# A change to a kernel

A Trainium2 kernel in Tile. Each change is traced through the code before it is run; then its result is given, and at the end why.

## The inputs

From the reference program:

~~~python
D_MODEL = 1024
BATCH = 1
SEQ = 512
DEPTH = 2
DEC_BATCH = 8
DEC_SEQ = 1
PAST_LEN = 1024
PAGE_SIZE = 128
N_A_LAYERS = DEPTH // 2
N_B_LAYERS = DEPTH - N_A_LAYERS
D_PLE = 256
EPS = 1e-6
D_RNN = (5 * D_MODEL) // 4
N_RG_BLOCKS = 16
RG_BLOCK = D_RNN // N_RG_BLOCKS
RG_CONV_W = 4
RG_C = 8.0
D_FF = 3 * D_MODEL
FFN_CONV_W = 3
HEAD_DIM = 64
N_HEADS = D_MODEL // HEAD_DIM
N_KV_HEADS = 2
HPG = N_HEADS // N_KV_HEADS
L_CMP = 32
D_CMP = 16
CMP_HIDDEN = 2 * HEAD_DIM
L_SLC = 64
N_SEL = 16
WINDOW = 512
Q_BLOCK = 128
ROPE_THETA = 10000.0
NEG = -1e30
kernel_name = 'hawk_nsa_yoco_decoder_step'
~~~

The reference program's inputs, by name, type and shape:

~~~text
x_prompt: float32 [1, 512, 1024]
x_sample: float32 [8, 1, 1024]
p_prompt: float32 [2, 1, 512, 256]
p_sample: float32 [2, 8, 1, 256]
cache_cmp_kv: float32 [80, 128, 2, 2, 64]
cache_slc_kv: float32 [80, 128, 2, 2, 64]
cache_win_kv: float32 [8, 512, 2, 2, 64]
state_rg_conv: float32 [1, 8, 3, 1280]
state_rg_h: float32 [1, 8, 1280]
state_ffn_conv: float32 [2, 8, 2, 6144]
page_table: int32 [8, 8]
g_mix: float32 [2, 1024]
g_ffn: float32 [2, 1024]
g_ple: float32 [2, 1024]
g_final: float32 [1024]
rg_w_in: float32 [1, 1024, 2560]
rg_conv_w: float32 [1, 4, 1280]
rg_conv_b: float32 [1, 1280]
rg_w_a: float32 [1, 16, 80, 80]
rg_b_a: float32 [1, 16, 80]
rg_w_x: float32 [1, 16, 80, 80]
rg_b_x: float32 [1, 16, 80]
rg_lambda: float32 [1, 1280]
rg_w_out: float32 [1, 1280, 1024]
g_kv: float32 [1024]
w_kv: float32 [1024, 768]
cmp_pos: float32 [32, 2, 64]
cmp_w1: float32 [2, 2048, 128]
cmp_b1: float32 [2, 128]
cmp_w2: float32 [2, 128, 64]
attn_w_qg: float32 [1, 1024, 1072]
attn_w_o: float32 [1, 1024, 1024]
ffn_w_up: float32 [2, 1024, 6144]
ffn_conv_w: float32 [2, 3, 6144]
ffn_conv_b: float32 [2, 6144]
ffn_w_down: float32 [2, 3072, 1024]
ple_w_in: float32 [2, 256, 1024]
ple_w_gate: float32 [2, 1024, 1024]
~~~

## The kernel

This version passes the check below. Parts that the changes do not touch are left out, as marked.

~~~python
from contextlib import ExitStack
import numpy as np
import concourse.bass as bass
import concourse.tile as tile
from concourse import mybir
from concourse._compat import with_exitstack
F32 = mybir.dt.float32
F32R = mybir.dt.float32r
BF = mybir.dt.bfloat16
I32 = mybir.dt.int32
AF = mybir.ActivationFunctionType
OP = mybir.AluOpType
# ... lines 13 to 15 left out
NP = 512
NS = 8
NT = NP + NS
HN = NT // 2
# ... lines 20 to 58 left out
VECS = (("g_mix", 16), ("g_ffn", 16), ("g_ple", 16), ("g_final", 8), ("g_kv", 8), ("rg_conv_w", 40),
# ... lines 60 to 66 left out
def pack(inputs):
# ... lines 68 to 72 left out
    for m in range(10):
        ks = gate_tiles(m)
        lo, hi = m * 128, m * 128 + 128
        for gi, n in enumerate(("rg_w_a", "rg_w_x")):
            for ki, k in enumerate(ks):
                o = GOFF[m] + (gi * len(ks) + ki) * 128
                for b in range(lo // 80, (hi - 1) // 80 + 1):
                    c0, c1 = max(lo, b * 80), min(hi, b * 80 + 80)
                    p0, p1 = max(k * 128, b * 80), min(k * 128 + 128, b * 80 + 80)
                    if p0 < p1:
                        gates[p0 - k * 128:p1 - k * 128, o + c0 - lo:o + c1 - lo] = \
                            a[n][0, b, p0 - b * 80:p1 - b * 80, c0 - b * 80:c1 - b * 80]
# ... lines 85 to 94 left out
def kernel_body(ctx: ExitStack, tc: tile.TileContext, I, O):
# ... lines 96 to 99 left out
    PP = scope.enter_context(tc.tile_pool(name="ps", bufs=1, space=PSUM))
# ... lines 101 to 107 left out
    def MM():
        return PP.tile([128, 2, 512], F32, name="mm", tag="mm", bufs=pbuf["mm"])
    def TR():
        return PP.tile([128, 512], F32, name="tr", tag="tr", bufs=pbuf["tr"])
# ... lines 112 to 119 left out
    def split(src, hi, lo, hi_eng=None, lo_eng=None):
        if hi_eng is None or hi_eng is act:
            act.activation(hi, src, AF.Copy)
# ... lines 123 to 125 left out
    def splits(*items):
        for src, hi, lo in items:
            act.activation(hi, src, AF.Copy)
# ... lines 129 to 149 left out
    def x_block(tb):
        rows = 128 if tb < 4 else NS
        for q in range(0, 8, 4):
            ps = TR()
# ... lines 154 to 159 left out
    def V(name, i=0):
        c = voff[name] + i
        return vec[:, c:c + 1]
# ... lines 163 to 183 left out
    class Stream:
# ... lines 185 to 189 left out
        def add(self, load, cols, views):
            c = len(self.chunks)
            self.chunks.append((load, cols))
            for q, v in enumerate(views):
                self.units.append((c, v, q == len(views) - 1))
# ... lines 195 to 229 left out
    def add_cols(w, K, c0, n):
        wv = w.rearrange("(k p) n -> p k n", p=128)
        def load(raw):
            sp.dma_start(k3(raw[:, :K * 256], K), wv[:, :, c0 + n * 128:c0 + n * 128 + 256])
        ws.add(load, K * 256, [
            (lambda raw, q=q: (k3(raw[:, :K * 256], K)[:, :, q * 128:(q + 1) * 128], K, 128)) for q in range(2)])
    def add_dense(w, K, c0, N):
        for n in range(0, N, 2):
            add_cols(w, K, c0, n)
# ... lines 239 to 275 left out
    def ffn_order():
        o = []
        for c in range(3):
            for jj in range(8):
                o.append(("up", 8 * c + jj))
                if c and jj == 0:
                    o.append(("down", c - 1))
        o.append(("down", 2))
        return o
    def emit_k(ps, h, l, ki, xh, xl, first, last, m=128):
        seq = ((h, xh), (h, xl), (l, xh))
        for q, (w, xx) in enumerate(seq):
            for hf in range(2):
                pe.matmul(ps[:m, hf, 0:HN], w[:, ki, :m], xx[:, hf * HN:(hf + 1) * HN],
                          start=first and q == 0, stop=last and q == 2)
    def dense(N, K, rhs, post, kouter=1, parts=1, m=128, n0=0, mid=None, at=None):
        n = n0
        while n < N:
            g = min(kouter if n == n0 else 1, N - n)
            us = [[ws.take() for _ in range(parts)] for _ in range(g)]
            pss = [MM() for _ in range(g)]
            kk = K // parts
            for k in range(K):
                for a in range(g):
                    h, l = us[a][k // kk][1]
                    emit_k(pss[a], h, l, k % kk, rhs[k][0], rhs[k][1], k == 0, k == K - 1, m)
                if at is not None and k in at:
                    at[k]()
            if mid is not None:
                mid()
            for a in range(g):
                for u, _ in us[a]:
                    ws.done(u)
                post(n + a, pss[a])
            ws.ahead()
            n += g
    class Norm:
# ... lines 313 to 322 left out
        def rstd(self):
            acc = self.acc[:, :NT]
            ps = TR()
            for c in range(5):
                c0 = c * 128 if c < 4 else NT - 128
                pe.matmul(ps[:, 2 * c:2 * c + 2], acc[:, c0:c0 + 128], onesf, start=True, stop=True)
# ... lines 329 to 344 left out
        def bcast(self, y, c0=120):
            r = T()
            ps = TR()
# ... lines 348 to 350 left out
            ps = TR()
            pe.transpose(ps[:, 0:128], y[:, 4:5].to_broadcast([128, 128]), ident)
            act.copy(r[:, NP:NT], ps[:, c0:c0 + NS])
# ... lines 354 to 356 left out
    def make_xg(xj, g):
        h, l = T(F32R), T(F32R)
        act.activation(h[:, :NT], xj, AF.Copy, scale=g)
# ... lines 360 to 396 left out
    def xg_part(j, c0, c1, eng):
        h, l = (t[:, c0:c1] for t in xg[j])
        act.activation(h, x[:, j, c0:c1], AF.Copy, scale=V("g_mix", j))
        if eng is dve:
            dve.scalar_tensor_tensor(l, x[:, j, c0:c1], V("g_mix", j), f32(h), op0=OP.mult, op1=OP.subtract)
        else:
            tm = T()[:, c0:c1]
            eng.tensor_mul(tm, x[:, j, c0:c1], V("g_mix", j).to_broadcast([128, c1 - c0]))
            eng.tensor_sub(l, tm, f32(h))
    with tc.manual_schedule():
# ... lines 407 to 440 left out
        dense(1, 8, xg, lambda n, ps: xps.append(ps))
        dense(2, 8, xg, lambda n, ps: xps.append(ps), n0=1)
        ws.stop = 3
        dense(3, 8, xg, lambda n, ps: xps.append(ps), n0=2, at={1: lambda: rst.append(nm.bcast(y, 0))})
# ... lines 445 to 478 left out
    def post_xr(m, ps):
        xr, xc = T(), T()
        pool.memset(xr[:, 0:3], 0.0)
        evac_scaled(xr[:, 3:3 + NT], ps, rstd)
        act.activation(xc[:, :NT], xr[:, 3:3 + NT], AF.Identity, scale=V("rg_conv_w", 30 + m), bias=V("rg_conv_b", m))
        pool.tensor_copy(st_c[:, :, m], xr[:, NP:NP + 11])
        xq.append((m, xr, xc))
        if m:
            conv_xr()
    def conv_xr():
        m, xr, xc = xq.pop(0)
        for d in (1, 2, 3):
            dve.scalar_tensor_tensor(xc[:, :NP], xr[:, 3 - d:3 - d + NP], V("rg_conv_w", (3 - d) * 10 + m),
                                     xc[:, :NP], op0=OP.mult, op1=OP.add)
        pool.tensor_add(xc[:, NP:NT], xc[:, NP:NT], pre[:, m, :])
        h, l = T(F32R), T(F32R)
        split(xc[:, :NT], h[:, :NT], l[:, :NT])
# ... lines 496 to 503 left out
    def gates(m):
# ... lines 505 to 507 left out
        pr, pi = MM(), MM()
        for gi, ps in enumerate((pr, pi)):
# ... lines 510 to 513 left out
        act.activation(halves(r[:, :NT]), pr[:, :, 0:HN], AF.Sigmoid, bias=V("rg_b_a", m))
        act.activation(halves(i[:, :NT]), pi[:, :, 0:HN], AF.Sigmoid, bias=V("rg_b_x", m))
        xc = T()
        pool.tensor_add(xc[:, :NT], f32(xcs[m][0][:, :NT]), f32(xcs[m][1][:, :NT]))
        pool.tensor_mul(i[:, :NT], i[:, :NT], xc[:, :NT])
        rr[m], xi[m] = r, i
        ws.ahead()
    def decay(m):
        r = rr[m][:, :NT]
        ae = aa[m] = T()
        act.activation(ae[:, :NT], r, AF.Exp, scale=rgs[:, 1, m:m + 1])
        act.activation(r, r, AF.Tanh, scale=rgs[:, 0, m:m + 1])
# ... lines 526 to 556 left out
    SLOTS = ["e0 e1 r0 e2 r1 e3 r2", "e4 r3 e5 r4 e6 r5", "e7 r6 e8 r7 e9 r8 r9",
             "s0 s1 d0 s2 d1 s3 d2 c0 s4 d3 c1 s5 d4 c2", "s6 d5 c3 s7 d6 c4 s8 s9 d7 c5 g0 g1 g2 g3",
# ... lines 559 to 576 left out
    def state_rows(stash, nr, dst):
        w = nr * 10
        ps = TR()
# ... lines 580 to 593 left out
    def ple_in(t):
        ph, pl = [T(F32R) for _ in range(2)], [T(F32R) for _ in range(2)]
        for a in range(2):
            for col, blocks in ((0, [(t[q // 2][:, (q % 2) * 256 + a * 128:(q % 2) * 256 + (a + 1) * 128], 128)
                                     for q in range(4)]),
                                (NP, [(t[2][:NS, a * 128:(a + 1) * 128], NS)])):
                ps = TR()
# ... lines 601 to 606 left out
    def pin_units(pt):
        res = []
        for g in range(2):
            u, (h, l) = ws.take()
            for n in range(4):
                ps = MM()
# ... lines 613 to 617 left out
                res.append(t)
# ... lines 619 to 622 left out
    def into_x(gname, goff, nm, out):
        def post(n, ps):
            xn = x[:, n, :]
            dve.tensor_add(halves(xn), halves(xn), ps[:, :, 0:HN])
            if nm is not None:
                out.append(make_xg(xn, V(gname, goff + n)))
# ... lines 629 to 641 left out
    def ffn(i, xg, rstd, pv, nm, xgn):
# ... lines 643 to 645 left out
        def half(j, ps):
# ... lines 647 to 650 left out
            act.activation(t[:, :NT], up[:, 2:2 + NT], AF.Identity, scale=V("ffn_conv_w", 144 * i + 96 + j), bias=V("ffn_conv_b", 48 * i + j))
            for d in (1, 2):
                dve.scalar_tensor_tensor(t[:, :NP], up[:, 2 - d:2 - d + NP], V("ffn_conv_w", 144 * i + (2 - d) * 48 + j),
# ... lines 654 to 666 left out
        for kind, v in ffn_order():
# ... lines 668 to 672 left out
            else:
# ... lines 674 to 680 left out
                if last:
                    pins.append(pin_units(ple_in(pl)))
                dense(8, 8, rhs, p, n0=4)
        return st
    def ffn_state_out(i, st):
        for q0, n in ((0, 4), (4, 1)):
            ps = TR()
# ... lines 688 to 701 left out
    def ple(i, xg, rstd, pin, after, n0=0, N=8):
# ... lines 703 to 732 left out
    def after0(n):
        xgk.append(make_xg(x[:, n, :], V("g_kv", n)))
# ... lines 735 to 749 left out
    ps = TR()
# ... lines 751 to 757 left out
    act.activation(poshl[:, :, :, 0], posf, AF.Copy)
# ... lines 759 to 763 left out
    def cmp_bias():
        ps = TR()
# ... lines 766 to 773 left out
    def cmp_bias_t(brow):
        ps = TR()
# ... lines 776 to 778 left out
        for j in range(2):
            dve.scalar_tensor_tensor(bias[:, j, 2:3], bias[:, j, 0:1], V("cmp_b1", j), bias[:, j, 1:2],
# ... lines 781 to 784 left out
    def rope(src):
        ps = MM()
        rot = T()
        for hf in range(2):
            pe.matmul(ps[:, hf, 0:HN], rmat, src[:, hf * HN:(hf + 1) * HN], start=True, stop=True)
# ... lines 790 to 798 left out
    def kv_rows(tb):
        ps, t = TR(), T()
        c0 = tb * 128
        for q in range(4):
            pe.transpose(ps[:, q * 128:(q + 1) * 128], kv[2 + q][:, c0:c0 + 128], ident)
        act.copy(t[:, 0:512], ps)
        for q, name in enumerate(("slc_kv_prompt", "win_kv_prompt")):
            sp.dma_start(O[name][0, c0:c0 + 128].rearrange("t j g d -> t (j g d)"), t[:, q * 256:(q + 1) * 256])
# ... lines 807 to 809 left out
    def kv_rows_sample():
        ps = TR()
# ... lines 812 to 819 left out
    def cmp_rows(tb):
        ps, t = TR(), T()
        c0, rows = (tb * 128, 128) if tb < 4 else (NP, NS)
        for q in range(2):
            pe.transpose(ps[:rows, q * 128:(q + 1) * 128], kv[q][:, c0:c0 + rows], ident)
        dve.tensor_copy(t[:rows, 0:256], ps[:rows, 0:256])
        dst = (O["cmp_kv_prompt"][0, c0:c0 + 128].rearrange("t j g d -> t (j g d)") if tb < 4
# ... lines 827 to 838 left out
    NB = 6
# ... lines 840 to 844 left out
    def s1_rows(gr, j, q):
        raw = raws[gr, q]
        for g in range(2):
            t = T()
            (act.copy if g else dve.tensor_copy)(k3(t[:, 0:512], 8), raw[:, :, j, g * 64:(g + 1) * 64])
            gts.setdefault((gr, j), []).append(t)
# ... lines 851 to 861 left out
    def s1_t(gr, j, i):
        h, l = W(), W()
        hv_, lv_ = (q[:, 0:128 * NB].rearrange("p (t q b) -> p t q b", t=2, b=NB) for q in (h, l))
        for b0, n in ((0, 4), (4, 2)):
# ... lines 866 to 868 left out
            ps = TR()
# ... lines 870 to 876 left out
    def s1_m(gr, j, i):
        if j == 0 and i == 0:
            hps[gr] = MM()
        ps = hps[gr][:, j, 0:NH]
        h, l = fls.pop((gr, j, i))
        for n, (t, off) in enumerate(((0, 0), (0, 1), (1, 0), (1, 1))):
            wh, wl = w1(j, off * 8 + t * 4 + i)
            c0 = t * 64 * NB + off * NB
            xh, xl = h[:, c0:c0 + NH], l[:, c0:c0 + NH]
# ... lines 886 to 895 left out
    def s1_out(gr):
# ... lines 897 to 900 left out
        ps = MM()
# ... lines 902 to 962 left out
    with tc.manual_schedule():
# ... lines 964 to 967 left out
        dense(2, 8, xgk, post_kv, kouter=2,
              at={4: root_k, 5: lambda: w1_split(0, 0, 2), 6: seq(bcast_k, lambda: w1_split(0, 2, 4))})
        scope.close()
        PP = scope.enter_context(tc.tile_pool(name="ps", bufs=1, space=PSUM))
        pbuf = dict(mm=2, tr=4)
        s1_raw(0, 0)
        dense(3, 8, xgk, post_kv, n0=2, at={3: lambda: rope_kv(2), 4: lambda: w1_split(1, 0, 2)})
        dense(4, 8, xgk, post_kv, n0=3, at={3: lambda: rope_kv(4), 4: lambda: w1_split(1, 2, 4)})
# ... lines 976 to 981 left out
        dense(6, 8, xgk, post_kv, n0=5, at={4: lambda: s1_t(*steps[0]), 6: lambda: s1_t(*steps[1])})
# ... lines 983 to 990 left out
        for n in range(len(steps)):
# ... lines 992 to 1000 left out
            elif n == 4:
                kv_rows_sample()
            elif n < 10:
# ... lines 1004 to 1006 left out
            if 15 <= n < 23:
                j = n - 15
                xgm.append(make_xg(x[:, j, :], V("g_mix", 8 + j)))
# ... lines 1010 to 1016 left out
        PP = scope.enter_context(tc.tile_pool(name="ps", bufs=1, space=PSUM))
        pbuf = dict(mm=3, tr=2)
        dense(1, 8, xgm, post_g, m=48, at={4: lambda: s1_out(2)})
# ... lines 1020 to 1029 left out
    def gate_t():
        ps = TR()
# ... lines 1032 to 1044 left out
    def qstack(src, e):
        t = T(F32R)
        a, o = slice(e * 64, (e + 1) * 64), slice((1 - e) * 64, (2 - e) * 64)
        act.activation(t[a, :NP], src[a, :NP], AF.Copy)
# ... lines 1049 to 1051 left out
    def cmp_quad(qd):
        g = qd // 2
        ps = TR()
# ... lines 1055 to 1076 left out
    def cmp_t(qd, pr):
        pt = TR()
# ... lines 1079 to 1088 left out
    def post_q(n, ps):
# ... lines 1090 to 1093 left out
        if n == 6:
            for q in range(6):
                qpt.append(W() if q < 4 else T(F32R))
# ... lines 1097 to 1111 left out
    def kstack(g, br, part=None):
        s = kv[2 + 2 * br][g * 64:(g + 1) * 64, :NP]
        own, oth = (slice(q * 64, (q + 1) * 64) for q in (g, 1 - g))
        if not part:
# ... lines 1116 to 1118 left out
            act.activation(h[own, :NP], s, AF.Copy)
            dve.tensor_sub(l[own, :NP], s, f32(h[own, :NP]))
        h, l = kst[br, g]
        if part != 0:
            act.activation(h[oth, :NP], s, AF.Copy)
# ... lines 1124 to 1134 left out
    def sample_k(b):
# ... lines 1136 to 1139 left out
        pss = []
        for q in range(3):
            ps = TR()
# ... lines 1143 to 1151 left out
        prev.append((kh, kl, wh, wl))
# ... lines 1153 to 1188 left out
    def sample_i():
        ps = TR()
# ... lines 1191 to 1206 left out
    def ptiles(src, n, dg):
        res = []
        for q in range(n // 4):
            ps = TR()
# ... lines 1211 to 1218 left out
    def sample_p(part):
        if part == 0:
            ps = TR()
# ... lines 1222 to 1240 left out
    def sample_v(n, part):
# ... lines 1242 to 1247 left out
        ps = TR()
# ... lines 1249 to 1257 left out
        later.append(out)
# ... lines 1259 to 1263 left out
    def sample_o():
        ps = TR()
# ... lines 1266 to 1279 left out
    def scores(h, i):
# ... lines 1281 to 1283 left out
        if i < 2:
            ps = TR() if h < 2 else SC()
# ... lines 1286 to 1295 left out
        else:
            pss = [SC(), SC()]
            for br in range(2):
                for q in range(2):
                    pe.matmul(pss[br][:, 0:n], l, kst[br, g][q][:, 0:n], start=q == 0, stop=False)
                pe.matmul(pss[br][:, i * 128:n], idb, mdb, start=False, stop=True)
            P_[h, i] = [q[:, 0:n] for q in pss], None
# ... lines 1303 to 1342 left out
    def transp(h, i, br):
        p = P_[h, i][0]
        ps = TP[br] = TR()
# ... lines 1346 to 1352 left out
        ps = TP.pop(br)
# ... lines 1354 to 1403 left out
    def wo_split(q):
# ... lines 1405 to 1408 left out
        wo.append((h, l))
# ... lines 1410 to 1417 left out
    def wo_mm(a, js):
        while len(wps) <= a:
            wps.append([SC() if 2 * len(wps) + hf < 3 else TR() for hf in range(2)])
        for j in js:
            h, l = wo[2 * a + j // 4]
            for q, (w, xx) in enumerate(((h, 0), (h, 1), (l, 0))):
                for hf in range(2):
                    pe.matmul(wps[a][hf][:, 0:HN], w[:, j % 4, :], OT[j][xx][:, hf * HN:(hf + 1) * HN],
                              start=j == 0 and q == 0, stop=j == 7 and q == 2)
    def attend(k):
# ... lines 1428 to 1476 left out
        elif WK <= k < WK + 6:
# ... lines 1478 to 1487 left out
        elif k == VS[-1] + 2:
            sample_o()
    dense(7, 8, xgm, post_q)
    def post_q7(n, ps):
# ... lines 1492 to 1494 left out
        act.activation(qst[7][0][:, :NP], t[:, :NP], AF.Copy)
# ... lines 1496 to 1498 left out
    with tc.manual_schedule():
        scope.close()
        PP = scope.enter_context(tc.tile_pool(name="ps", bufs=1, space=PSUM))
        pbuf = dict(mm=2, tr=3, o=1)
        dense(8, 8, xgm, post_q7, n0=7, at={2: lambda: after_q(6), 4: lambda: sample_k(0)})
# ... lines 1504 to 1511 left out
        PP = scope.enter_context(tc.tile_pool(name="ps", bufs=1, space=PSUM))
# ... lines 1513 to 1515 left out
        ps = cmp_quad(3)
# ... lines 1517 to 1542 left out
                qs_[b - 3] = qstack(qr[0], b - 3)
        qrh = qrl = prev = None
        ps_n = TR()
        mm3(ps_n[:, 0:8], qah[:, 0:128], qal[:, 0:128], knh, knl, True, True)
        qah = qal = None
        qpt.clear()
        maskb = cst[:, CMB:CMB + 8]
        sl, pw = W(F32), T()
        for q in range(2):
            dve.tensor_tensor(sl[:, q * 512:(q + 1) * 512].rearrange("p (r k e) -> p r k e", r=4, e=8),
                              ps_sl[q].rearrange("p (r k e) -> p r k e", k=16, e=8),
                              mk[:, 2, :].unsqueeze(1).unsqueeze(3).to_broadcast([128, 4, 16, 8]), op=OP.add)
        dve.tensor_reduce(col(11), ps_w, AX.X, OP.max, negate=True)
        act.activation(pw[:, 0:512], ps_w, AF.Exp, bias=col(11), accum_out=col(12))
        attend(-1)
        for n in range(3):
            v_load(n)
        dve.tensor_mul(mk[:, 3, 0:8], ps_n[:, 0:8], maskb)
        dve.tensor_reduce(col(5), mk[:, 3, 0:8], AX.X, OP.add)
        dve.tensor_reduce(col(6), sl[:, 0:1024], AX.X, OP.max)
        dve.tensor_tensor(col(6), col(6), col(5), op=OP.max)
        dve.tensor_scalar(col(7), col(6), -1.0, None, op0=OP.mult)
        act.activation(sl[:, 0:1024], sl[:, 0:1024], AF.Exp, bias=col(7), accum_out=col(8))
        act.activation(col(9), col(5), AF.Exp, bias=col(7))
        dve.reciprocal(col(13), col(12))
        dve.tensor_mul(col(13), col(13), g128[:, 2:3])
        dve.tensor_scalar(dgs[:, 128:256], ident, col(13), None, op0=OP.mult)
        attend(0)
        dve.tensor_add(col(8), col(8), col(9))
        dve.reciprocal(col(10), col(8))
        dve.tensor_mul(col(10), col(10), g128[:, 1:2])
        dve.tensor_scalar(dgs[:, 0:128], ident, col(10), None, op0=OP.mult)
        dve.tensor_mul(col(9), col(9), col(10))
        dve.tensor_scalar(pn[:, 0:8], maskb, col(9), None, op0=OP.mult)
        ps_sl = ps_w = ps_c = None
        for u in range(1, NU + 6):
            attend(u)
        nm, xgn = Norm(), []
        for a in range(3):
            wo_mm(a, (7,))
        for a in range(3):
            for hf in range(2):
                xc = x[:, a, hf * HN:(hf + 1) * HN]
                dve.tensor_add(xc, xc, wps[a][hf][:, 0:HN])
        ws.ahead()
        for a in range(3):
            xgn.append(make_xg(x[:, a, :], V("g_ffn", 8 + a)))
            nm.add(x[:, a, :])
        wps.clear()
        wo.clear()
    scope.close()
    PP = scope.enter_context(tc.tile_pool(name="ps", bufs=1, space=PSUM))
    pbuf = dict(mm=3, tr=2)
    pvf = ffn_state(1)
    dense(8, 8, OT, into_x("g_ffn", 8, nm, xgn), n0=3)
    OT = None
    rstd = nm.full()
    nm, xgp = Norm(), []
    st = ffn(1, xgn, rstd, pvf, nm, xgp)
    rstd = nm.full()
    ffn_state_out(1, st)
    nmf = Norm()
    yw, ys, fin = {}, [], {}
    hcols = [(0, 256), (256, NT)]
    def after1(n):
        nmf.add(x[:, n, :])
        fin[n] = T()
        act.activation(fin[n][:, :NT], x[:, n, :], AF.Copy, scale=V("g_final", n))
        if n:
            final_t(n - 1)
    def final_t(n, halves_=(0, 1)):
        if not yw:
            for h in range(2):
                for q in range(2):
                    yw[h, q] = W(F32)
            ys.extend([T(), T()])
        t = fin[n]
        q, a = n // 4, slice((n % 4) * 128, (n % 4 + 1) * 128)
        ps = TR()
        for h in halves_:
# ... lines 1623 to 1629 stand in the diff
        if 1 in halves_:
# ... lines 1631 to 1637 stand in the diff
        for k in range(8):
            for q, (w, xx) in enumerate(((h, xgp[k][0]), (h, xgp[k][1]), (l, xgp[k][0]))):
                pe.matmul(ps[:, hf, 0:c1 - c0], w[:, k, :], xx[:, c0:c1], start=k == 0 and q == 0, stop=k == 7 and q == 2)
            if at is not None and k in at:
                at[k]()
    def last_post(n, ps, hf):
        c0, c1 = hcols[hf]
        if n not in zq:
            zq[n], sqs[n], fin[n] = T(), T(), T()
        z, xc = zq[n][:, c0:c1], x[:, n, c0:c1]
        dve.tensor_mul(z, ps[:, hf, 0:c1 - c0], rstd[:, c0:c1])
        act.activation(z, z, AF.Sigmoid)
# ... lines 1650 to 1661 stand in the diff
                      start=n == 6 and q == 0, stop=n == 7 and q == 1 + hf)
    def last_root(hf):
        return nmf.root(k3(ones_ps[hf][:, 0:4 + 2 * hf], 2 + hf)[:, :, 0])
    def last_out(y, hf):
        for q in range(2):
            for t in range(2):
                v = k3(yw[hf, q], 2)[:, t, :]
                if t:
                    act.activation(v, v, AF.Copy, scale=y[:, t:t + 1])
                else:
                    dve.tensor_scalar(v, v, y[:, t:t + 1], None, op0=OP.mult)
            sp.dma_start(O["y_prompt"][0, hf * 256:(hf + 1) * 256, q * 512:(q + 1) * 512].rearrange("(t p) c -> p t c", p=128),
                         k3(yw[hf, q], 2))
    with tc.manual_schedule():
        us = [ws.take() for _ in range(2)]
        pss = [MM() for _ in range(2)]
        ple_tail(5, after1)
        last_mm(us[0], pss[0], 0)
# ... lines 1680 to 1693 stand in the diff
        for q in range(2):
            t = ys[q][:, 0:512]
            dve.tensor_scalar(t, t, y[:, 2:3], None, op0=OP.mult)
            sp.dma_start(O["y_sample"].rearrange("b t d -> (b t) d")[:, q * 512:(q + 1) * 512], t[120:128, :])
_INS = ['x_prompt', 'x_sample', 'p_prompt', 'p_sample', 'cache_cmp_kv', 'cache_slc_kv', 'cache_win_kv',
        'state_rg_conv', 'state_rg_h', 'state_ffn_conv', 'page_table', 'g_mix', 'g_ffn', 'g_ple', 'g_final',
        'rg_w_in', 'rg_conv_w', 'rg_conv_b', 'rg_w_a', 'rg_b_a', 'rg_w_x', 'rg_b_x', 'rg_lambda', 'rg_w_out',
        'g_kv', 'w_kv', 'cmp_pos', 'cmp_w1', 'cmp_b1', 'cmp_w2', 'attn_w_qg', 'attn_w_o',
        'ffn_w_up', 'ffn_conv_w', 'ffn_conv_b', 'ffn_w_down', 'ple_w_in', 'ple_w_gate']
_PACKED = [n for n, _ in VECS] + ["rg_w_a", "rg_w_x", "state_rg_h"]
_OUTS = [('y_prompt', (1, 512, 1024)), ('y_sample', (8, 1, 1024)),
         ('cmp_kv_prompt', (1, 512, 2, 2, 64)), ('cmp_kv_sample', (8, 1, 2, 2, 64)),
         ('slc_kv_prompt', (1, 512, 2, 2, 64)), ('slc_kv_sample', (8, 1, 2, 2, 64)),
         ('win_kv_prompt', (1, 512, 2, 2, 64)), ('win_kv_sample', (8, 512, 2, 2, 64)),
         ('rg_conv_prompt', (1, 1, 3, 1280)), ('rg_conv_sample', (1, 8, 3, 1280)),
         ('rg_h_prompt', (1, 1, 1280)), ('rg_h_sample', (1, 8, 1280)),
         ('ffn_conv_prompt', (2, 1, 2, 6144)), ('ffn_conv_sample', (2, 8, 2, 6144))]
def kernel(**inputs):
    import concourse.bacc as bacc
    from concourse.bass_utils import run_bass_kernel_spmd
    nc = bacc.Bacc("TRN2", target_bir_lowering=False, num_devices=1)
    arrays = pack(inputs)
    I = {n: nc.dram_tensor("in_" + n, a.shape, mybir.dt.from_np(a.dtype), kind="ExternalInput").ap()
         for n, a in arrays.items()}
    O = {n: nc.dram_tensor("out_" + n, s, F32, kind="ExternalOutput").ap() for n, s in _OUTS}
    with tile.TileContext(nc) as tc:
        kernel_body(tc, I, O)
    r = run_bass_kernel_spmd(nc, [{"in_" + n: a for n, a in arrays.items()}], core_ids=[0])
    return tuple(r.results[0]["out_" + n] for n, _ in _OUTS)
~~~

## The check

Each version is built for the chip and then run in the instruction-level simulator with its race detector on. The run must end, and the outputs must be finite and agree with the reference within bounds. A version can fail by a data race, a semaphore race, a deadlock, NaN or inf, wrong values, a read of memory that it has not written, or a refusal by the build. The simulator fills memory that was never written with NaN and refuses most reads of bytes that still belong to an earlier tile. Tile gives a tile its slot at its first write; tiles of one tag take their slots in the order in which the code first writes them, while other ready work may be reordered; a deadlock over slots is found when the kernel is built.

## Change 1, to the kernel above

~~~diff
--- before.py
+++ after.py
@@ -1623,7 +1623,7 @@
             for tb in (2 * h, 2 * h + 1):
                 pe.transpose(ps[:, tb * 128:(tb + 1) * 128], t[:, tb * 128:(tb + 1) * 128], ident)
         if 1 in halves_:
-            ps2 = TR()
+            ps2 = ps if len(halves_) == 1 else TR()
             pe.transpose(ps2[:, 0:128], t[:, NT - 128:NT], ident)
         for h in halves_:
             (act.copy if n % 2 else dve.tensor_copy)(k3(yw[h, q], 2)[:, :, a], k3(ps[:, h * 256:(h + 1) * 256], 2))
@@ -1631,7 +1631,7 @@
             (dve.tensor_copy if n % 2 else act.copy)(ys[q][:, a], ps2[:, 0:128])
     pin1 = pins.pop()
     ple(1, xgp, rstd, pin1, after1, 0, 6)
-    zq, sqs, ones_ps = {}, {}, {}
+    zq, sqs, ones_ps, ones_mm = {}, {}, {}, []
     def last_mm(u, ps, hf, at=None):
         c0, c1 = hcols[hf]
         h, l = u[1]
@@ -1650,12 +1650,16 @@
         dve.tensor_mul(z, z, pin1[n][:, c0:c1])
         dve.tensor_add(xc, xc, z)
         act.activation(sqs[n][:, c0:c1], xc, AF.Square)
-        act.activation(fin[n][:, c0:c1], xc, AF.Copy, scale=V("g_final", n))
         if n == 6:
             dve.tensor_add(sqs[6][:, c0:c1], sqs[6][:, c0:c1], nmf.acc[:, c0:c1])
+        elif hf:
+            last_ones(7, 1)
+        act.activation(fin[n][:, c0:c1], xc, AF.Copy, scale=V("g_final", n))
     def last_ones(n, hf):
         if n == 6:
-            ones_ps[hf] = TR()
+            if hf == 0:
+                ones_mm.append(MM())
+            ones_ps[hf] = ones_mm[0][:, hf, 0:10]
         for q, c in enumerate((0, 1) if hf == 0 else (2, 3, 4)):
             c0 = c * 128 if c < 4 else NT - 128
             pe.matmul(ones_ps[hf][:, 2 * q:2 * q + 2], sqs[n][:, c0:c0 + 128], onesf,
@@ -1680,14 +1684,15 @@
         last_post(6, pss[0], 0)
         last_mm(us[1], pss[1], 0, at={1: lambda: final_t(5)})
         last_post(7, pss[1], 0)
-        last_mm(us[0], pss[0], 1, at={2: lambda: last_ones(6, 0), 4: lambda: final_t(6, (0,))})
+        last_mm(us[0], pss[0], 1, at={1: lambda: last_ones(6, 0), 3: lambda: final_t(6, (0,)),
+                                      5: lambda: last_ones(7, 0), 7: lambda: final_t(7, (0,))})
+        y = last_root(0)
         last_post(6, pss[0], 1)
-        last_mm(us[1], pss[1], 1, at={2: lambda: last_ones(7, 0), 4: lambda: final_t(7, (0,))})
-        last_post(7, pss[1], 1)
-        last_out(last_root(0), 0)
+        last_mm(us[1], pss[1], 1)
         last_ones(6, 1)
         final_t(6, (1,))
-        last_ones(7, 1)
+        last_post(7, pss[1], 1)
+        last_out(y, 0)
         y = last_root(1)
         final_t(7, (1,))
         last_out(y, 1)
~~~

### Trace

**Step 1. Hunks.**
- `final_t`: for one-half calls `ps2` becomes `ps`, one bank of tag `tr` instead of two.
- A list `ones_mm` is added.
- `last_post`: the Copy into `fin[n]` moves to the end. For n=7, hf=1 it now calls `last_ones(7, 1)` first.
- `last_ones`: `ones_ps[hf]` moves from a `TR()` tile to `ones_mm[0][:, hf, 0:10]`, half of one `mm` tile.
- Schedule: `last_ones(7,0)`, `final_t(7,(0,))` and `last_root(0)` move earlier. `last_ones(6,1)` and `final_t(6,(1,))` now precede `last_post(7, pss[1], 1)`. `last_out(y, 0)` follows it.

**Step 2. Does `ps2 = ps` overlap within the bank?** With `halves_ == (1,)`, tb is 2 then 3, writing ps columns 256:384 and 384:512. The extra transpose writes 0:128 from `t[:, NT - 128:NT]`, which is t columns 392:520. The copy for h=1 reads ps 256:512, and the ys copy reads 0:128. The ranges are disjoint. A transpose with `first_mm` clears bits and not data, and four transposes packed in one bank are described by the Trainium skill (PSUM — Partial Sum Buffer) as fine because nothing accumulates. For `(0,)` the branch `if 1 in halves_` is not entered. For `(0, 1)` the length is 2, so a fresh `TR()` is taken as before; sharing there would have overwritten tb=0. The copies are on two engines (act for one, dve for the other) and now read one bank. The skill calls two readers in one bank and quadrant a collision unless something orders them, and its notes on PSUM place that serialising on the tracker of same-bank pairs within a tensor. Both reads are of one tile, so the tracker covers them.

**Step 3. Bank count for the ones tile.** `pbuf = dict(mm=3, tr=2)`: three mm tiles of [128,2,512] fp32 are 4 KiB per partition, two banks each, 6 in all. Two tr banks make 8. Live mm tiles in the tail are `pss[0]`, `pss[1]` and `ones_mm[0]`, three. The first write of the ones tile is in `last_mm(us[0], pss[0], 1)` at k=1, after first writes of both pss tiles and after `ple_tail(5, after1)`, which belongs to the last preceding output. Nothing later calls `MM()`. If n=5's tile was the third live one, its reader was issued before, so the slot is released without waiting on anything later. No cycle arises on the printed lines; the body of `ple_tail` is left out.

**Step 4. TR slots.** After `final_t(5)` with two tiles, the order is 6/(0,), 7/(0,), 6/(1,), 7/(1,), one tile each, all read within the same call. The long-held ones tiles have left this tag. Two slots suffice.

**Step 5. Accumulation bits of the ones groups.** hf=0: `last_ones(6,0)` q=0 has start and writes 0:2 of bank 0; q=1 has no start and writes 2:4, where the bits were just cleared, so it overwrites. `last_ones(7,0)` adds at 0:2 and 2:4, with stop at q=1. hf=1: `last_ones(6,1)` starts in the second bank, since index hf steps 512 fp32, exactly 2 KiB. It writes 0:2, 2:4, 4:6; `last_ones(7,1)` adds to all three and stops at q=2. Would the hf=1 start clear hf=0's bits? The zero region is only the bank of the output, and hf=0 is complete by then. No matmul to another region falls into these banks.

**Step 6. Is `ones_ps[1]` set before use?** `last_post(7, pss[1], 1)` calls `last_ones(7,1)`. `last_ones(6, 1)` stands above it in the schedule and assigns `ones_ps[1]` from `ones_mm[0]`, which was appended at hf=0. For `last_post(7, pss[1], 0)`, `elif hf` is false; for n=6 the first branch is taken. So (7,1) is issued exactly once, the old explicit call being gone. No double count.

**Step 7. Data readiness.** `last_ones(6,0)` at k=1 reads `sqs[6][:, 0:256]`, written with acc added by `last_post(6, pss[0], 0)` earlier. `last_ones(7,0)` at k=5 reads `sqs[7][:, 0:256]`, squared in `last_post(7, pss[1], 0)`, also earlier. `final_t(7,(0,))` at k=7 reads fin[7] 0:256, written by the same call. `last_ones(6,1)` reads c0 = 256, 384, 392, up to 520; `last_post(6, pss[0], 1)` wrote 256:520 before it. `last_ones(7,1)` follows the Square of 256:520. `final_t(6,(1,))` reads fin[6] 256:520, whose Copy still belongs to `last_post(6,..,1)`. `final_t(7,(1,))` comes after `last_post(7,..,1)`, whose Copy is now last but inside it.

**Step 8. Outputs.** `last_out(y, 0)` scales yw[0,0] and yw[0,1]. The last column block of yw[0,1] comes from `final_t(7,(0,))`, issued before. `y` still names the hf=0 result, since `y = last_root(1)` comes after. The second root feeds yw[1,*] and, through `y[:, 2:3]`, ys rows 120:128, which are tokens 512:520. Correct.

**Step 9. The early root.** `last_root(0)` now precedes `last_post(6, pss[0], 1)`, which reads `nmf.acc[:, c0:c1]`. Does root write acc, or take a slot freed only later? Its body is left out. Its argument is a view of PSUM columns. The read of `ones_ps[0][:, 0:4]` follows `last_ones(7,0)`, so all four are written; the view splits into [128,2,2] as before. Between root and its use no printed line takes a fresh `T()`: zq, sqs, fin for 6 and 7 exist from hf=0, and yw and ys from the first `final_t`. No printed `T()` thus has to wait for a slot between them.

**Step 10. Bank sharing across engines.** Root reads ones bank 0 while PE later writes ones bank 1 and pss[1] bank 1; these are different banks. In `last_mm(us[0], pss[0], 1)` PE writes pss[0] bank 1 while bank 0 was already read. Operands of the ones matmuls are unchanged in type, and no GpSimd or DMA touches PSUM.

**Step 11. Weighing.** No fault follows from the printed lines. The riskiest new access is the accumulation of both ones groups in one mm tile, closed by `ones_mm[0][:, hf, 0:10]` giving each group its own bank. What remains open is the unseen body of root, now run before acc's last read. The forecast is a pass.

Verdict before the run: it passes the check (chance of passing: 84 in 100).

### Result

The version passed the check.

## Why change 1 passed

A near version read memory that it had not written, or went out of bounds:

~~~text
RuntimeError: Attempt to read data for sbuf tensor w_19302 (id: 1919) accessed memory that's potentially conflicting with
  - w_19239 (line 105, id: 1913)
~~~

From that version to this one:

~~~diff
--- before.py
+++ after.py
@@ -1685,10 +1685,13 @@
         last_mm(us[1], pss[1], 0, at={1: lambda: final_t(5)})
         last_post(7, pss[1], 0)
-        last_mm(us[0], pss[0], 1, at={2: lambda: last_ones(6, 0), 4: lambda: final_t(6, (0,))})
+        last_mm(us[0], pss[0], 1, at={1: lambda: last_ones(6, 0), 3: lambda: final_t(6, (0,)),
+                                      5: lambda: last_ones(7, 0), 7: lambda: final_t(7, (0,))})
+        y = last_root(0)
         last_post(6, pss[0], 1)
-        last_mm(us[1], pss[1], 1, at={1: lambda: last_ones(7, 0), 2: lambda: last_out(last_root(0), 0),
-                                      3: lambda: final_t(7, (0,)), 5: lambda: last_ones(6, 1),
-                                      7: lambda: final_t(6, (1,))})
+        last_mm(us[1], pss[1], 1)
+        last_ones(6, 1)
+        final_t(6, (1,))
         last_post(7, pss[1], 1)
+        last_out(y, 0)
         y = last_root(1)
         final_t(7, (1,))
~~~

`last_out(y, 0)` scales in place, then stores, whole views of `yw[0, 0]` and `yw[0, 1]`. Each view is two token blocks of 512 columns. `final_t(n)` fills only one 128-column block per token block, and `yw[0, 1]` collects n = 4 to 7. Its last columns, 384:512 of each token block, come only from `final_t(7, (0,))`. That call must be issued before `last_out`.

In the near version `last_out(last_root(0), 0)` hung at k=2 and `final_t(7, (0,))` at k=3 of the same `last_mm`. So the scale read columns of `yw[0, 1]` that nothing had yet written. The slot still carried an earlier `w` tile's bytes. The message names two `w` tiles in potential conflict, and `yw` comes from `W(F32)`. That the pair is `yw[0, 1]` and its slot's previous holder is likely; the message does not name it.

Here `7: lambda: final_t(7, (0,))` sits in the first hf=1 product, and `last_out(y, 0)` follows `last_post(7, pss[1], 1)`. The deciding rule, that most reads of bytes still belonging to an earlier tile are refused, comes from the check's statement and the message.

The rearranged PSUM is also sound. The two ones groups occupy separate banks of one `mm` tile, and the shared transpose bank holds disjoint ranges, 256:512 and 0:128.

The trace in hindsight. The forecast was right. Step 8 decided it: the last block of `yw[0,1]` comes from `final_t(7,(0,))`, "issued before". That is exactly the order the near version broke, though the step gives it one sentence and step 11 ranks the PSUM bank sharing as riskier. Recounted, step 2 misattributes: the skill's PSUM notes describe the compiler back end's scheduler ordering such accesses, while the tracker of same-bank pairs within a tensor is Tile's own. The pass settles for this check the doubts of steps 3 and 9, which rested on the left-out bodies of `ple_tail` and root: the third `mm` tile is obtained and the earlier root does no damage. Step 2's reliance on same-tile tracking for the two readers of one bank is likewise not contradicted; on a chip, not run.

To carry over. When a scale-and-store of a whole staging tile is moved earlier, list every call that fills a column block of that tile and check that each is issued before the first whole-tile read.
